# A change to a kernel

A Trainium2 kernel in Tile. Each change is traced through the code before it is run; then its result is given, and at the end why.

## The inputs

From the reference program:

~~~python
D_MODEL = 1024
BATCH = 1
SEQ = 1024
DEPTH = 1
DEC_BATCH = 8
DEC_SEQ = 8
PAST_LEN = 256
PAGE_SIZE = 128
RET_HEADS = 4
RET_DK = 128
RET_DV = 256
RET_QK = RET_HEADS * RET_DK
RET_V = RET_HEADS * RET_DV
RET_CHUNK = 128
ROPE_BASE = 10000.0
POOL_WINDOWS = (2, 4, 8, 16)
POOL_GROUPS = 4
POOL_GDIM = 128
POOL_WIDTH = POOL_GROUPS * POOL_GDIM
POOL_BUF = 15
NSA_HEADS = 8
NSA_KV_HEADS = 2
NSA_GROUP = NSA_HEADS // NSA_KV_HEADS
NSA_DH = 64
NSA_WIDTH = NSA_HEADS * NSA_DH
NSA_KV = NSA_KV_HEADS * NSA_DH
L_CMP = 32
L_SEL = 64
N_SEL = 16
WINDOW = 512
Q_BLOCK = 128
FORCE_SCORE = 1e4
N_BUCKETS = 32
MAX_DIST = 128
EPS = 1e-6
IN_SIZES = (RET_QK, RET_QK, RET_V, RET_V,
            POOL_WIDTH, POOL_WIDTH,
            NSA_WIDTH, NSA_KV, NSA_KV, NSA_KV, NSA_KV, NSA_KV, NSA_KV, 3 * NSA_HEADS, NSA_WIDTH,
            3 * D_MODEL)
D_IN = sum(IN_SIZES)
kernel_name = "hybrid_retention_pool_nsa_decoder_step"
~~~

The reference program's inputs, by name, type and shape:

~~~text
x_prompt: float32 [1, 1024, 1024]
x_sample: float32 [8, 8, 1024]
state_ret: float32 [1, 8, 4, 128, 256]
state_pool: float32 [1, 8, 15, 512]
cache_win: float32 [1, 8, 256, 2, 2, 64]
cache_cmp: float32 [1, 20, 128, 2, 2, 64]
cache_sel: float32 [1, 20, 128, 2, 2, 64]
page_table: int32 [8, 2]
norm_gain: float32 [1, 1024]
w_in: float32 [1, 1024, 8984]
w_pool: float32 [1, 4, 128, 128]
pool_scale: float32 [1, 512]
pe_cmp: float32 [1, 32, 2, 2, 64]
w_ck: float32 [1, 64, 64]
w_cv: float32 [1, 64, 64]
w_br_a: float32 [1, 1024, 1024]
w_br_b: float32 [1, 512, 1024]
w_br_c: float32 [1, 512, 1024]
w_out: float32 [1, 1024, 1024]
rel_bias: float32 [32, 8]
final_gain: float32 [1024]
~~~

## The kernel

This version passes the check below. Parts that the changes do not touch are left out, as marked.

~~~python
import math
from collections import deque
from contextlib import ExitStack
import numpy as np
import concourse.bass as bass
import concourse.tile as tile
from concourse import mybir
F32 = mybir.dt.float32
F16 = mybir.dt.float16
BF16 = mybir.dt.bfloat16
I32 = mybir.dt.int32
AF = mybir.ActivationFunctionType
ALU = mybir.AluOpType
PSUM = bass.MemoryType.PSUM
DRAM = bass.MemoryType.DRAM
P = 128
NTOK = 1088
NT = 9
NKT = 8
KSEG = ((0, 384), (384, 384), (768, 320))
N_EARLY = 2
NHL, NPT = 2, 2
LAG = 2
ND = (4,)*8
GA2 = 6
NSTAGE = 4
NEG = -1.0e30
CLAMP = -1.0e29
LOW = -3.0e38
LN_PS = math.log(1024.0)
LMIN = 1024.0e-30
WS = 64.0
IWS = 1.0 / 64.0
Y0 = 1040
NY = 2048
C_RET = 0
C_RG = 2048
C_PU = 3072
C_PG = 3584
C_NQ = 4096
C_KV = 4608
C_NG = 5400
C_MG = 5912
def _bucket(dist):
    n = np.maximum(dist, 0)
    nf = np.maximum(n, 1).astype(np.float32)
    large = 16 + (np.log(nf / np.float32(16)) / np.float32(math.log(8.0)) * np.float32(16)).astype(np.int32)
    return np.where(n < 16, n, np.minimum(large, 31))
def shape_constants():
    f32 = np.float32
    c = {}
    c["c_ident"] = np.eye(P, dtype=f32)
    a4 = np.zeros((P, 4), f32)
    a4[np.arange(P), np.arange(P) // 32] = 1.0 / 32
# ... lines 55 to 63 left out
    pos = np.concatenate([np.arange(1024), np.tile(256 + np.arange(8), 8)]).astype(f32)
# ... lines 65 to 92 left out
    c["c_pcnt"] = pc.astype(f32)
    return c
class Kern:
    def __init__(self, ctx, tc, d, stage=99):
        self.tc = tc
        self.nc = tc.nc
        self.d = d
        self.ctx = ctx
        self.stage = stage
        self.n = 0
        self.wq = tc.nc.sync
        self.post = None
    def nm(self, s):
        self.n += 1
        return f"{s}_{self.n}"
    def pool(self, es, name, bufs=1, space=None, side=None):
        kw = {"reuse_waits": "tile"}
        if space is not None:
            kw["space"] = space
        if side is not None:
            kw["side"] = side
        return es.enter_context(self.tc.tile_pool(name=name, bufs=bufs, **kw))
    def run(self):
        ctx = self.ctx
        right = ExitStack()
        self.setup(ctx)
        with ExitStack() as es:
            self.kvstore(es)
            with ExitStack() as e1:
                self.phase_kv(e1)
            rp = self.pool(right, "gate", side="right")
            self.ga = [rp.tile([P, GA2, 17, 2, 64], F16, name="ga")]
            self.gc = rp.tile([P, 4, 17, 2, 64], F16, name="gc")
            with ExitStack() as e1:
                sp = self.pool(e1, "attw", bufs=2)
                ps = self.pool(e1, "aps", bufs=1, space=PSUM)
                self.wq = self.nc.scalar
                deque(self.silu_c(sp, self.gc, C_NG, ps), 0)
                fill = self.silu_c(sp, self.ga[0], C_RG, ps)
                self.prompt_attention(sp, ps, fill)
                with self.tc.issue_after(self.after.ins):
                    deque(fill, 0)
                self.wq = self.nc.sync
        if GA2 < 8:
            self.ga.append(self.pool(right, "gate2", side="right").tile([P, 8 - GA2, 17, 2, 64], F16, name="ga2"))
        with ExitStack() as eo:
            self.smc = self.pool(eo, "smc")
            with ExitStack() as es:
                self.retention(es, self.pool(es, "rps", bufs=1, space=PSUM))
            self.gb = self.pool(right, "gbp", side="right").tile([P, 4, 17, 2, 64], F16, name="gb")
            with ExitStack() as es:
                ps = self.pool(es, "sps", bufs=1, space=PSUM)
                sp = self.pool(es, "smp", bufs=1)
                pool = self.pooling(es, ps)
                next(pool)
                self.sample_attention(sp, ps)
                next(pool, None)
        with ExitStack() as es:
            self.output(es, right)
        if self.post:
            self.post(self)
    def wsplit(self, hi, lo, raw):
        nc = self.nc
        nc.scalar.activation(hi, raw, AF.Copy, scale=WS)
        nc.vector.scalar_tensor_tensor(lo, raw, WS, hi, op0=ALU.mult, op1=ALU.subtract)
    def load_c(self, *srcs):
        nc = self.nc
        raw = self.wp.tile([P, 1024], F32, tag="raw", name=self.nm("raw"), bufs=2)
        o = 0
        for src in srcs:
            n = src.shape[0]
            self.wq.dma_start(raw[:, o:o + n].rearrange("p (k c) -> p k c", c=P),
                              src.rearrange("(k p) c -> p k c", p=P))
            o += n
        hi = self.wp.tile([P, 8, P], F16, tag="whi", name=self.nm("whi"), bufs=2)
        lo = self.wp.tile([P, 8, P], F16, tag="wlo", name=self.nm("wlo"), bufs=2)
        self.wsplit(hi.rearrange("p k c -> p (k c)"), lo.rearrange("p k c -> p (k c)"), raw)
        return hi, lo
    def load_t(self, pool, cols, tag, bufs, out=None, spare=(), between=None):
        nc = self.nc
        n = sum(x[1] for x in cols)
        hi, lo = out or [pool.tile([P, 8, n], F16, tag=tag + x, name=self.nm(tag + x), bufs=bufs) for x in "hl"]
        w = self.d["w_in"][0]
        for k in range(8):
            if between and k == 4:
                between()
            if 3 <= k < 3 + len(spare):
                raw = spare[k - 3]
            else:
                raw = self.wp.tile([P, 1024], F32, tag="raw", name=self.nm("raw"), bufs=2)
            o = 0
            for c0, m in cols:
                nc.sync.dma_start(raw[:, o:o + m], w[k * P:(k + 1) * P, c0:c0 + m])
                o += m
            self.wsplit(hi[:, k, :], lo[:, k, :], raw[:, :n])
        return hi, lo
    def proj_t(self, out, hi, lo, t, c0, n):
        nc = self.nc
        m = self.tm(t)
        if t == 8:
            return self.cols2(out, self.xh[:, :, 1024:NTOK], self.xl[:, :, 1024:NTOK], hi, lo, c0, n)
        for k in range(8):
            xh = self.xh[:, k, t * P:t * P + m]
            xl = self.xl[:, k, t * P:t * P + m]
            nc.tensor.matmul(out, xh, hi[:, k, c0:c0 + n], start=(k == 0), stop=False)
            nc.tensor.matmul(out, xh, lo[:, k, c0:c0 + n], start=False, stop=False)
            nc.tensor.matmul(out, xl, hi[:, k, c0:c0 + n], start=False, stop=(k == 7))
    def cols2(self, out, xh, xl, hi, lo, c0, n):
        nc = self.nc
        n2 = n // 2
        for k in range(8):
            for a, b, c in ((xh, hi, 0), (xh, lo, 1), (xl, hi, 2)):
                for s in range(2):
                    cs = slice(c0 + s * n2, c0 + s * n2 + n2)
                    nc.tensor.matmul(out[s * 64:s * 64 + 64, :n2], a[:, k, :], b[:, k, cs],
                                     start=(k == 0 and c == 0), stop=(k == 7 and c == 2), tile_position=(0, s * 64))
    def proj_c(self, out, hi, lo, s0, n, ks=range(8)):
        nc = self.nc
        for k in ks:
            xh = self.xh[:, k, s0:s0 + n]
            xl = self.xl[:, k, s0:s0 + n]
            nc.tensor.matmul(out, hi[:, k, :], xh, start=(k == 0), stop=False)
            nc.tensor.matmul(out, hi[:, k, :], xl, start=False, stop=False)
            nc.tensor.matmul(out, lo[:, k, :], xh, start=False, stop=(k == 7))
    def evac(self, out, c0, ps, n, m):
        nc = self.nc
        if m == P:
            nc.scalar.activation(out[:, c0:c0 + n], ps[:, :n], AF.Copy, scale=IWS)
            return
        for s in range(2):
            nc.scalar.activation(out[:64, c0 + s * (n // 2):c0 + (s + 1) * (n // 2)], ps[s * 64:s * 64 + 64, :n // 2],
                                 AF.Copy, scale=IWS)
    @staticmethod
    def tm(t):
        return 64 if t == 8 else P
    def setup(self, es):
        nc, d = self.nc, self.d
        self.cp = self.pool(es, "const")
        self.pp = self.pool(es, "persist")
        self.wp = self.pool(es, "wpipe")
        self.dr = self.pool(es, "scratch", space=DRAM)
        cp = self.cp
        self.ident = cp.tile([P, P], F32, name="ident")
        self.id16 = cp.tile([P, P], F16, name="id16")
        self.a4 = cp.tile([P, 4], F32, name="a4")
        self.half = cp.tile([P, 1], F32, name="half")
        nc.vector.memset(self.half, -0.5)
        self.xh = self.pp.tile([P, 8, NTOK], F16, name="xh")
        self.xl = self.pp.tile([P, 8, NTOK], F16, name="xl")
    def norm_tile(self, xp, ps, gain, t):
        nc, d = self.nc, self.d
        m = self.tm(t)
        x = xp.tile([P, 1024], F32, tag="x", name=self.nm("x"), bufs=2)
# ... lines 246 to 255 left out
        xs = xp.tile([P, 1024], F32, tag="xs", name=self.nm("xs"), bufs=2)
        ss = xp.tile([P, 2], F32, tag="ss", name=self.nm("ss"), bufs=2)
# ... lines 258 to 267 left out
        for q in range(2):
            tp = ps.tile([P, 4, P], F32, tag="tk", name=self.nm("tp"), bufs=2)
# ... lines 270 to 276 left out
    def rsqrt(self, out, ss, scale):
        nc = self.nc
        m = out.shape[0]
        nc.vector.tensor_scalar(out, ss, scale, 1e-6, op0=ALU.mult, op1=ALU.add)
        nc.gpsimd.tensor_tensor(out, out, self.half[:m], op=ALU.pow)
    def kvstore(self, es):
        self.ac = self.pool(es, "attc")
        ac = self.ac
        self.kst = ac.tile([P, 8, 1024], F16, name="kst")
        self.qst = ac.tile([P, 8, 1024], F16, name="qst")
        self.vst = ac.tile([P, 8, 2, 2, 2, 64], F16, name="vst")
        self.kcst = ac.tile([P, 2, 2, 32], F16, name="kcst")
        self.vbd = ac.tile([P, 2, 2, 4, 64], F16, name="vbd")
        self.lnb = ac.tile([P, 1], F32, name="lnb")
        self.tnear = ac.tile([P, 8, 256], F32, name="tnear")
        self.tcmp = ac.tile([P, 8, 60], F32, name="tcmp")
        self.cfar = ac.tile([P, 8], F32, name="cfar")
        self.gate = ac.tile([P, 8, 24], F32, name="gate")
        self.wmask = ac.tile([P, P], BF16, name="wmask")
        self.idb = ac.tile([P, P], BF16, name="idb")
        pp = self.pp
        self.kns = pp.tile([P, 4, 64], F16, name="kns")
        self.vns = pp.tile([P, 2, 2, 64], F16, name="vns")
        self.qsts = pp.tile([P, 2, 8, 8, 8], F16, name="qsts")
        self.gates = pp.tile([P, 4, 3], F32, name="gates")
        self.pm = pp.tile([P, 2], F32, name="pm")
        self.wckd = pp.tile([P, 2, 64], F32, name="wckd")
        self.wcvd = pp.tile([P, 64], F32, name="wcvd")
        self.btab = self.dr.tile([8, NY], F32, name="btab")
    def bias_tables(self, bp, ps):
        nc, d = self.nc, self.d
        rb = bp.tile([33, 32], F32, name="rb", bufs=1)
# ... lines 309 to 311 left out
        pt = ps.tile([P, 512], F32, tag="pj", name="btp", bufs=3)
        oh = []
        for s in range(4):
            oh.append(bp.tile([33, 512], F32, tag="oh", name=self.nm("oh"), bufs=4))
# ... lines 316 to 318 left out
        bt = bp.tile([P, 512], F32, name="bt", bufs=1)
# ... lines 320 to 322 left out
        wm = bp.tile([P, P], F32, name="wm", bufs=1)
# ... lines 324 to 327 left out
        cf = bp.tile([P, 8], F32, name="cf", bufs=1)
        nc.sync.dma_start(cf, d["rel_bias"][31:32, :].broadcast_to([P, 8]))
        nc.vector.tensor_scalar(self.cfar, cf, 8.0, None, op0=ALU.mult)
        for c in range(4):
            tr = bp.tile([P, 2, 256], F32, tag="tr", name=self.nm("tr"), bufs=1)
# ... lines 333 to 336 left out
        tcr = bp.tile([P, 8, 10], F32, name="tcr", bufs=1)
# ... lines 338 to 341 left out
    def cmp_weights(self, bp, ps):
        nc, d = self.nc, self.d
        pe = bp.tile([32, 256], F32, name="pe", bufs=1)
        nc.sync.dma_start(pe, d["pe_cmp"][0].rearrange("l a g d -> l (a g d)"))
        pt = ps.tile([P, 2], F32, tag="cm", name="pmps")
        for a in range(2):
            nc.tensor.matmul(pt[:, a:a + 1], pe[:, a * P:(a + 1) * P], self.a4[:32, 0:1], start=True, stop=True)
        nc.vector.tensor_copy(self.pm, pt)
        for g in range(2):
            for r in range(2):
                nc.sync.dma_start(self.wckd[g * 64:(g + 1) * 64, r, :], d["w_ck"][0])
            nc.sync.dma_start(self.wcvd[g * 64:(g + 1) * 64, :], d["w_cv"][0])
    def bt_ap(self, off, ap):
        b = self.btab[:, :]
        return bass.AP(tensor=b.tensor, offset=b.offset + off, ap=ap)
    def phase_kv(self, es):
# ... lines 358 to 362 left out
        gain = kp.tile([P, 1024], F32, name="gain", bufs=1)
        self.norm_tile(kp, ps, gain, 0)
        nq = [wk.tile([P, 8, 512], F16, name="nq" + x) for x in "hl"]
        spare = [x.rearrange("p k c -> p (k c)").bitcast(F32)[:, o:o + 1024] for x in nq for o in (0, 1024)]
        kh, kl = self.load_t(wk, [(C_KV, 792)], "kv", 1, spare=spare, between=lambda: self.norm_tile(kp, ps, gain, 1))
        cmt = kp.tile([P, 2, 32], F32, name="cmt", bufs=1)
# ... lines 369 to 383 left out
    def cmp_prompt(self, kp, ps, cmt):
        nc = self.nc
        nc.vector.memset(self.vbd, 0.0)
        cmr = kp.tile([P, 4, 32], F32, name="cmr", bufs=1)
        nc.vector.tensor_copy(cmr, cmt[:, 1:2, :].to_broadcast([P, 4, 32]))
        for g in range(2):
            gr = slice(g * 64, g * 64 + 64)
            kc = ps.tile([P, 32], F32, tag="kc", name=self.nm("kc"), bufs=2)
# ... lines 392 to 394 left out
            vc = ps.tile([P, 64], F32, tag="kc", name=self.nm("vc"), bufs=2)
# ... lines 396 to 400 left out
    def kv_tile(self, kp, bp, ps, kh, kl, cmt, t):
        nc, od = self.nc, self.d
        m = self.tm(t)
        kvz = kp.tile([P, 792], F32, tag="kvz", name=self.nm("kvz"), bufs=2)
        pa = ps.tile([P, 512], F32, tag="pj", name=self.nm("pj"), bufs=3)
        self.proj_t(pa, kh, kl, t, 0, 512)
        self.evac(kvz, 0, pa, 512, m)
        pb = ps.tile([P, 512], F32, tag="pj", name=self.nm("pj"), bufs=3)
# ... lines 409 to 424 left out
        kd = kp.tile([P, 2, 2, 2, 2, 64], F16, tag="kd", name=self.nm("kd"))
        for br in range(2):
# ... lines 427 to 434 left out
        tk = ps.tile([P, 8, P], F16, tag="tk", name=self.nm("tk"), bufs=2)
# ... lines 436 to 450 left out
        else:
            for br in range(2):
                vin = kvz[:64, 384 + 256 * br:512 + 256 * br].rearrange("p (g c) -> p g c", c=64)
                vo = self.vns[br * 64:br * 64 + 64]
                vt = kp.tile([64, 2, 2, 64], F16, tag="vt", name=self.nm("vt"))
# ... lines 456 to 458 left out
        ge = kp.tile([P, 24], F32, tag="ge", name=self.nm("ge"))
        nc.scalar.activation(ge[:m], kvz[:m, 768:792], AF.Exp, scale=-1.0)
        nc.vector.tensor_scalar(ge[:m], ge[:m], 1.0, None, op0=ALU.add)
        if t < 8:
            nc.vector.reciprocal(self.gate[:, t, :], ge)
            cmps = ps.tile([P, 2, 4], F32, tag="cm", name=self.nm("cm"))
# ... lines 465 to 469 left out
        else:
            gs = kp.tile([64, 24], F32, name="gs", bufs=1)
            nc.vector.reciprocal(gs, ge[:64])
            gsd = self.dr.tile([64, 24], F32, name="gsd")
# ... lines 474 to 483 left out
    def q_tile(self, kp, ps, qh, ql, t):
# ... lines 485 to 487 left out
        pq = ps.tile([P, 512], F32, tag="pj", name=self.nm("pj"), bufs=3)
        self.proj_t(pq, qh, ql, t, 0, 512)
        qs = kp.tile([P, 8, 2, 64], F16, tag="qs", name=self.nm("qs"))
# ... lines 491 to 495 left out
        else:
            qz = kp.tile([P, 1024], F32, tag="x", name="qz", bufs=2)[:64, :512]
# ... lines 498 to 500 left out
            qt = kp.tile([P, 8, 2, 64], F16, tag="qs", name=self.nm("qs"))
            nc.vector.tensor_tensor(qt[:64, :, 0, :], qz, qs[:64, :, 0, :], op=ALU.subtract)
        tq = ps.tile([P, 8, P], F16, tag="tk", name=self.nm("tq"), bufs=2)
        for h in range(8):
            nc.tensor.transpose(tq[:, h, :m], qs[:m, h].rearrange("p a c -> p (a c)"), self.id16[:m, :m])
        if t < 8:
            nc.scalar.copy(self.qst[:, :, rows], tq)
            return
        for h in range(8):
            nc.tensor.transpose(tq[:64, h, 64:], qt[:64, h, 0], self.id16[:64, :64])
# ... lines 511 to 513 left out
    def prompt_attention(self, sp, ps, fill):
        order = range(8)
        heads = [(i, g, r) for i in order for g in range(2) for r in range(4)]
        sc, pr, out, oc = {}, {}, None, {}
        quota = 0.0
        for n in range(64 + LAG):
            if n < 64:
                sc[n] = self.head_scores(*heads[n], sp, ps)
            if n >= LAG:
                i, g, r = heads[n - LAG]
                if r == 0:
                    self.o = ps.tile([P, 2, 4, 64], F32, tag="o", name=self.nm("o"))
                s, nm, l = sc.pop(n - LAG)
                self.head_values(i, g, r, s, pr.pop(n - LAG), self.o, sp, ps)
                if r == 1 and out:
                    self.head_out(*out, sp, ps)
                if r == 3:
# ... lines 531 to 534 left out
            if n < 64:
                i = heads[n][0]
                quota += -0.12121212121212122 * (i + 1 + min(i + 1, 5)) + 3
                with self.tc.issue_after(self.after.ins):
                    while quota >= 1:
                        next(fill, None)
                        quota -= 1
                if n % 8 == 3:
                    oc[i] = self.cmp_attention(i, sp, ps)
        self.head_out(*out, sp, ps)
    @staticmethod
    def cuts(i):
        return i + 1, min(i + 1, 5), max(0, i + 1 - ND[i])
    def head_probs(self, i, r, sc, sp):
        nc = self.nc
        s, nm, l = sc
        ns, nw, np_ = self.cuts(i)
        turned = [None, None]
        for br, c0, d0, c1 in ((1, ns, ns, ns + nw), (0, 0, np_, ns)):
            c0, d0, c1 = c0 * P, d0 * P, c1 * P
            w = c1 - d0
            cast = (False)
            if w:
                hl = sp.tile([P, (10, 2 * max(ND))[br == 0] * P], F16, tag=f"hl{br}", name=self.nm("hl"), bufs=NHL)
                if not cast:
                    nc.scalar.activation(hl[:, :w], s[:, d0:c1], AF.Exp, bias=nm[:, br:br + 1], scale=0.125)
            nc.scalar.activation(s[:, c0:c1], s[:, c0:c1], AF.Exp, bias=nm[:, br:br + 1], scale=0.125,
                                 accum_out=l[:, 0, br, r:r + 1])
            if w:
                if cast:
                    nc.vector.tensor_copy(hl[:, :w], s[:, d0:c1])
                nc.gpsimd.tensor_tensor(hl[:, w:2 * w], s[:, d0:c1], hl[:, :w], op=ALU.subtract)
                t = sp.tile([P, (10, 2 * max(ND))[br == 0], P], F16, tag=f"pt{br}", name=self.nm("pt"), bufs=NPT)
                nc.sync.dma_start_transpose(t[:, :2 * w // P], hl[:, :2 * w])
                turned[br] = t
        return turned
    def head_values(self, i, g, r, s, turned, o, sp, ps):
        nc = self.nc
# ... lines 573 to 576 left out
        for b0 in range(0, np_, 4):
            n = min(4, np_ - b0)
            tp = ps.tile([P, 4, P], F32, tag="tr", name=self.nm("tp"), bufs=2)
            for b in range(n):
                nc.tensor.transpose(tp[:, b, :], s[:, (b0 + b) * P:(b0 + b + 1) * P], self.ident)
            ph = sp.tile([P, 4, P], F16, tag="ph", name=self.nm("ph"))
            pl = sp.tile([P, 4, P], F16, tag="pl", name=self.nm("pl"))
# ... lines 584 to 592 left out
    def cmp_attention(self, i, sp, ps):
        nc = self.nc
        rows = slice(i * P, i * P + P)
        s = ps.tile([P, 8, 32], F32, tag="s", name=self.nm("sc"), bufs=3)
# ... lines 597 to 600 left out
        sc = sp.tile([P, 8, 32], F32, tag="sc", name=self.nm("sc"), bufs=1)
        r0 = 28 - 4 * i
        nc.vector.tensor_tensor(sc, s, self.tcmp[:, :, r0:r0 + 32], op=ALU.add)
        st = sp.tile([P, 4, 8], F32, tag="st", name=self.nm("st"))
# ... lines 605 to 610 left out
        tp = ps.tile([P, 2, P], F32, tag="tr", name=self.nm("tp"), bufs=2)
        for g in range(2):
            nc.tensor.transpose(tp[:, g, :], sc[:, 4 * g:4 * g + 4, :].rearrange("p h c -> p (h c)"), self.ident)
        pc = sp.tile([P, 2, 2, P], F16, tag="pc", name=self.nm("pc"), bufs=1)
        nc.scalar.copy(pc[:, 0], tp)
        nc.vector.tensor_tensor(pc[:, 1], tp, pc[:, 0], op=ALU.subtract)
        o = ps.tile([P, 8, 64], F32, tag="tr", name=self.nm("oc"), bufs=2)
# ... lines 618 to 621 left out
        oc = sp.tile([P, 8, 64], F32, tag="oc", name=self.nm("oc"), bufs=1)
        nc.vector.tensor_tensor(oc, o, st[:, 3, :, None].to_broadcast([P, 8, 64]), op=ALU.mult)
        return oc
    def norm_gates(self, out, l, tmp, gate):
        nc = self.nc
        nc.vector.tensor_scalar(tmp, l, LMIN, None, op0=ALU.max)
        nc.vector.reciprocal(tmp, tmp)
        nc.vector.tensor_tensor(out, tmp, gate, op=ALU.mult)
    def head_scores(self, i, g, r, sp, ps):
# ... lines 631 to 639 left out
        s = sp.tile([P, 1664], F32, tag="S", name=self.nm("S"), bufs=3)
        st = sp.tile([P, 8], F32, tag="hst", name=self.nm("hst"), bufs=4)
        pn = ps.tile([P, 2, 256], F32, tag="s", name=self.nm("pn"), bufs=3)
        for br in range(2):
# ... lines 644 to 649 left out
        for br in range(2):
# ... lines 651 to 653 left out
        if far_w:
            pw = ps.tile([P, 512], F32, tag="s", name=self.nm("pw"), bufs=3)
# ... lines 656 to 661 left out
        for c in range(nfs):
            n = min(512, far_s - 512 * c)
            pf = ps.tile([P, 512], F32, tag="s", name=self.nm("pf"), bufs=3)
# ... lines 665 to 669 left out
        nm = sp.tile([P, 2], F32, tag="nm", name=self.nm("nm"), bufs=4)
        nc.vector.tensor_scalar(nm, st[:, 0:2], -0.125, LN_PS, op0=ALU.mult, op1=ALU.add)
        if r == 0:
            self.l = sp.tile([P, 3, 2, 4], F32, tag="l", name=self.nm("l"), bufs=4)
        return s, nm, self.l
    def far(self, out, in_, cf, m_in, m_out):
        self.nc.vector.tensor_scalar(out, in_, cf, m_in, op0=ALU.add, op1=ALU.max, accum_out=m_out)
    def head_norm(self, i, g, o, l, oc, sp):
        nc = self.nc
        gt = self.gate[:, i, 8:24].rearrange("p (b h) -> p b h", h=8)[:, :, 4 * g:4 * g + 4]
        self.norm_gates(l[:, 2], l[:, 0], l[:, 1], gt)
        ob = sp.tile([P, 2, 4, 64], F32, tag="ob", name=self.nm("ob"), bufs=1)
        f = l[:, 2].rearrange("p b h -> p (b h)")[:, :, None].to_broadcast([P, 8, 64])
        nc.vector.tensor_tensor(ob.rearrange("p b h c -> p (b h) c"), o.rearrange("p b h c -> p (b h) c"), f,
                                op=ALU.mult)
        nc.gpsimd.tensor_tensor(ob[:, 0], ob[:, 0], oc[:, 4 * g:4 * g + 4, :], op=ALU.add)
        nc.gpsimd.tensor_tensor(ob[:, 0], ob[:, 0], ob[:, 1], op=ALU.add)
        return ob
    def head_out(self, i, g, ob, sp, ps):
        nc = self.nc
        tp = ps.tile([P, 2, P], F32, tag="tr", name=self.nm("to"), bufs=2)
        for jj in range(2):
            nc.tensor.transpose(tp[:, jj, :], ob[:, 0, 2 * jj:2 * jj + 2, :].rearrange("p h c -> p (h c)"), self.ident)
        self.gated(self.gc, slice(2 * g, 2 * g + 2), slice(2 * i, 2 * i + 2), tp, sp)
    def gated(self, dst, js, cs, src, pool):
# ... lines 695 to 697 left out
        t = pool.tile([P, nj, ncs * 64], F32, tag="gtmp", name=self.nm("gtmp"))
# ... lines 699 to 711 left out
    def silu_c(self, sp, dst, c0, ps):
# ... lines 713 to 717 left out
        for j in range(nj):
# ... lines 719 to 721 left out
            for s0, n in KSEG:
                pj = ps.tile([P, 512], F32, tag="pj", name=self.nm("pj"), bufs=2)
# ... lines 724 to 727 left out
                th = sp.tile([P, 384], F32, tag="th", name=self.nm("th"), bufs=1)
# ... lines 729 to 732 left out
    def sample_prep(self, rp, ps):
        nc, d, sc = self.nc, self.d, self.smc
        ptab = rp.tile([P, 16], I32, name="ptab", bufs=1)
        pt = d["page_table"]
        nc.sync.dma_start(ptab, bass.AP(tensor=pt.tensor, offset=pt.offset, ap=[[0, P], [1, 16]]))
        idx = sc.tile([P, 16], I32, name="idx")
# ... lines 739 to 742 left out
        self.tcs = tcs = sc.tile([P, 256], F32, name="tcs")
        self.tnw = tnw = sc.tile([P, 4, 64], F32, name="tnw")
        self.tcc = tcc = sc.tile([P, 4, 64], F32, name="tcc")
        nc.vector.memset(tnw, NEG)
        nc.vector.memset(tcc, NEG)
        tr = rp.tile([P, 272], F32, name="sbr", bufs=1)
# ... lines 749 to 765 left out
        cmts = rp.tile([P, 2, 64], F32, name="cmts", bufs=1)
        raws = {}
        for c in range(18):
            if c < 16:
                raws[c] = rp.tile([P, 256], F32, tag="craw", name=self.nm("craw"), bufs=3)
                self.gather(raws[c], "cache_cmp", c)
            if c >= 2:
                raw = raws.pop(c - 2)
                cm = ps.tile([P, 2, 4], F32, tag="sa", name=self.nm("cms"), bufs=2)
# ... lines 775 to 780 left out
        self.kcs = kcs = sc.tile([P, 2, 64], F16, name="kcs")
        kch = sc.tile([P, 2, 64], F16, name="kch")
        self.vcs = vcs = sc.tile([64, 2, 2, 64], F16, name="vcs")
        for g in range(2):
            gr = slice(g * 64, g * 64 + 64)
            kc = ps.tile([P, 64], F32, tag="sa", name=self.nm("kc"), bufs=2)
# ... lines 787 to 790 left out
            vc = ps.tile([64, 64], F32, tag="sa", name=self.nm("vc"), bufs=2)
# ... lines 792 to 795 left out
    def gather(self, out, name, c):
        rows = self.d[name][0].rearrange("n p a g c -> (n p) (a g c)")
        self.nc.gpsimd.indirect_dma_start(out=out, out_offset=None, in_=rows,
                                          in_offset=bass.IndirectOffsetOnAxis(ap=self.sidx[:, c:c + 1], axis=0))
    def sample_attention(self, sp, ps):
# ... lines 801 to 804 left out
        gt = sp.tile([P, 4, 64], F32, name="sgt")
        for tt in range(4):
            raws = []
            for b in range(2):
                bb = 2 * tt + b
                raw = sp.tile([P, 2, 2, 256], F32, tag="sraw", name=self.nm("sraw"), bufs=4)
# ... lines 811 to 814 left out
            vs = sp.tile([P, 2, 2, 2, 2, 2, 64], F16, tag="svs", name=self.nm("svs"))
            ks = sp.tile([P, 2, 2, 2, 256], F16, tag="sks", name=self.nm("sks"))
            for b in range(2):
                kd = sp.tile([P, 4, 2, 2, 64], F16, tag="skd", name=self.nm("skd"))
# ... lines 819 to 823 left out
                tk = ps.tile([P, 8, P], F16, tag="sa", name=self.nm("stk"), bufs=2)
# ... lines 825 to 833 left out
            s1 = ps.tile([P, 2, 256], F32, tag="sb", name=self.nm("s1"), bufs=2)
            s2 = ps.tile([P, 3, 64], F32, tag="sb", name=self.nm("s2"), bufs=2)
# ... lines 836 to 847 left out
            s = sp.tile([P, 704], F32, tag="sS", name=self.nm("sS"))
            st = sp.tile([P, 24], F32, tag="sst", name=self.nm("sst"))
# ... lines 850 to 869 left out
            ta = ps.tile([P, 4, P], F32, tag="st", name=self.nm("ta"), bufs=1)
            for c in range(4):
                nc.tensor.transpose(ta[:, c, :], s[:, c * P:(c + 1) * P], self.ident)
            tb = ps.tile([P, 2, P], F32, tag="st", name=self.nm("tb"), bufs=1)
            nc.tensor.transpose(tb[:, 0, :], s[:, 512:640], self.ident)
            nc.tensor.transpose(tb[:64, 1, :], s[:, 640:704], self.ident)
            ph = sp.tile([P, 6, P], F16, tag="sph", name=self.nm("sph"))
            pl = sp.tile([P, 6, P], F16, tag="spl", name=self.nm("spl"))
# ... lines 878 to 882 left out
            o = ps.tile([P, 2, 64], F32, tag="sb", name=self.nm("so"), bufs=2)
# ... lines 884 to 895 left out
            oc = sp.tile([P, 2, 64], F32, tag="soc", name=self.nm("soc"))
            nc.vector.tensor_reduce(oc[:, 0, :], o.rearrange("p a c -> p c a"), axis=mybir.AxisListType.X, op=ALU.add)
            nc.vector.tensor_copy(oc[:, 1, :], oc[:, 0, :])
            to = ps.tile([P, 2, 8, 8], F32, tag="st", name=self.nm("sto"), bufs=1)
# ... lines 900 to 908 left out
    def retention(self, es, ps):
# ... lines 910 to 916 left out
        rope = rc.tile([P, 9, 2, P], F32, name="rope")
        nc.sync.dma_start(rope[:, 0:8], d["c_rope"][0:1024].rearrange("(t p) a c -> p t a c", p=P))
        nc.sync.dma_start(rope[:64, 8], d["c_rope"][1024:1088])
        mt = rc.tile([P, 4, P], F32, name="mt")
        nc.sync.dma_start(mt, d["c_mt"])
        mts = rc.tile([64, 4, 64], F32, name="mts")
        nc.sync.dma_start(mts, d["c_mts"])
        rv = rc.tile([P, 2, 2, 4], F32, name="rv")
        nc.sync.dma_start(rv, d["c_rv"])
        c2 = rc.tile([P, 2, 4], F32, name="c2")
        nc.vector.tensor_tensor(c2, rv[:, :, 0, :], rv[:, :, 0, :], op=ALU.mult)
        nc.vector.tensor_scalar(c2, c2, 1.0 / 256, None, op0=ALU.mult)
        seq = rc.tile([64, 4], F32, name="seq")
        nc.sync.dma_start(seq, d["c_seq"])
        seq16 = rc.tile([64, 4], F16, name="seq16")
        nc.vector.tensor_copy(seq16, seq)
        qm = rc.tile([P, 2, 8, 32], F16, name="qm")
        nc.vector.memset(qm, 0.0)
        am = rc.tile([64, 2, P], F16, name="amp")
# ... lines 936 to 942 left out
        for n in range(len(steps) + NSTAGE):
            z = None
            if n < len(steps):
                h, t = steps[n]
                z = ps.tile([P, 512], F32, tag="pj", name=self.nm("z"), bufs=2)
# ... lines 948 to 958 left out
    def early_gates(self, sp, ps):
        nc = self.nc
        self.egd = self.dr.tile([N_EARLY, P, NTOK], F32, name="egd")
        for e in range(N_EARLY):
            hi, lo = self.load_c(self.d["w_in"][0][:, C_MG + e * P:C_MG + (e + 1) * P])
            for s0, n in KSEG:
                pj = ps.tile([P, 512], F32, tag="pj", name=self.nm("eg"), bufs=2)
                self.proj_c(pj[:, :n], hi, lo, s0, n)
                th = sp.tile([P, 384], F32, tag="th", name=self.nm("th"), bufs=1)
                nc.scalar.activation(th[:, :n], pj[:, :n], AF.Tanh, scale=1.0 / 128)
                nc.sync.dma_start(self.egd[e, :, s0:s0 + n], th[:, :n])
    def ga_at(self, j):
        return (self.ga[0], j) if j < GA2 else (self.ga[1], j - GA2)
    def ret_tile(self, rp, ps, h, t, z, env):
# ... lines 973 to 977 left out
        rot = rp.tile([P, 2, P], F32, tag="rot", name=self.nm("rot"))
        r2 = rp.tile([P, 2, P], F32, tag="r2", name=self.nm("r2"), bufs=1)
# ... lines 980 to 985 left out
        vh = rp.tile([P, 256], F16, tag="vh", name=self.nm("vh"), bufs=3)
        vl = rp.tile([P, 256], F16, tag="vl", name=self.nm("vl"), bufs=3)
# ... lines 988 to 990 left out
        else:
            v32 = rp.tile([64, 256], F32, tag="v32", name=self.nm("v32"), bufs=1)
# ... lines 993 to 995 left out
        tp = ps.tile([P, 2, P], F32, tag="tr", name=self.nm("rtp"), bufs=2)
        for a in range(2):
            nc.tensor.transpose(tp[:, a, :m], rot[:m, a], self.ident[:m, :m])
        qh = rp.tile([P, 2, P], F16, tag="qh", name=self.nm("qh"), bufs=3)
        ql = rp.tile([P, 2, P], F16, tag="ql", name=self.nm("ql"), bufs=3)
        nc.scalar.copy(qh[:, :, :m], tp[:, :, :m])
        nc.vector.tensor_tensor(ql[:, :, :m], tp[:, :, :m], qh[:, :, :m], op=ALU.subtract)
        kh = rp.tile([P, P], F16, tag="kh", name=self.nm("kh"), bufs=3)
        kl = rp.tile([P, P], F16, tag="kl", name=self.nm("kl"), bufs=3)
# ... lines 1005 to 1009 left out
        at = ps.tile([P, P], F32, tag="sa", name=self.nm("at"), bufs=2)
        self.mm3(at[:m, :m], (qh[:, 1, :m], ql[:, 1, :m]), (qh[:, 0, :m], ql[:, 0, :m]), True, True)
        am = rp.tile([P, P], F32, tag="am", name=self.nm("am"))
        mask = mts[:, h, :] if t == 8 else mt[:, h, :]
        nc.vector.tensor_tensor(am[:m, :m], at[:m, :m], mask, op=ALU.mult)
        if t < 8:
            ah = rp.tile([P, P], F16, tag="ah", name=self.nm("ah"))
            al = rp.tile([P, P], F16, tag="al", name=self.nm("al"))
# ... lines 1018 to 1029 left out
        o = ps.tile([P, 256], F32, tag="sb", name=self.nm("ro"), bufs=2)
# ... lines 1031 to 1037 left out
        st = rp.tile([P, 4], F32, tag="rst", name=self.nm("rst"), bufs=4)
        ob = rp.tile([P, 256], F32, tag="ob", name=self.nm("ob"), bufs=3)
# ... lines 1040 to 1047 left out
    def padded(x):
        return x.rearrange("p (j x) -> p j x", x=32)[:, :, 0:16].rearrange("p j (f t) -> p j f t", t=8)
    def ret_out(self, rp, ps, h, t, ob, st):
        nc = self.nc
        nc.vector.tensor_scalar(ob, ob, st[:, 2:3], None, op0=ALU.mult)
        to = ps.tile([P, 2, P], F32, tag="tr", name=self.nm("rto"), bufs=2)
        for a in range(2):
            nc.tensor.transpose(to[:, a], ob[:, a * P:(a + 1) * P], self.ident)
        if t == 8:
            src = [self.padded(to[:, a]).rearrange("p j f t -> p f j t") for a in range(2)]
        else:
            src = to
        ga, j = self.ga_at(2 * h)
        self.gated(ga, slice(j, j + 2), slice(2 * t, 2 * t + self.tm(t) // 64), src, rp)
    def mm3(self, out, lhs, rhs, start, stop):
        nc = self.nc
        nc.tensor.matmul(out, lhs[0], rhs[0], start=start, stop=False)
        nc.tensor.matmul(out, lhs[0], rhs[1], start=False, stop=False)
        nc.tensor.matmul(out, lhs[1], rhs[0], start=False, stop=stop)
    def ret_state(self, rp, ps, h, t, state, k, v, gd):
        nc = self.nc
        pu = ps.tile([P, 256], F32, tag="sb", name=self.nm("ru"), bufs=2)
        self.mm3(pu, k, v, True, True)
        s = rp.tile([P, 256], F32, tag="S", name=self.nm("S"))
# ... lines 1072 to 1078 left out
        sh = rp.tile([P, 256], F16, tag="Sh", name=self.nm("Sh"))
        sl = rp.tile([P, 256], F16, tag="Sl", name=self.nm("Sl"))
# ... lines 1081 to 1083 left out
    def ret_load(self, rp, h, c):
        x = rp.tile([P, 2, 256], F32, tag="s0", name=self.nm("s0"), bufs=4)
        self.nc.sync.dma_start(x, self.d["state_ret"][0, 2 * c:2 * c + 2, h].rearrange("b k e -> k b e"))
        return x
    def ret_split(self, rp, x):
        xh = rp.tile([P, 2, 256], F16, tag="s0h", name=self.nm("s0h"))
        xl = rp.tile([P, 2, 256], F16, tag="s0l", name=self.nm("s0l"))
        self.nc.scalar.copy(xh, x)
        self.nc.vector.tensor_tensor(xl, x, xh, op=ALU.subtract)
        return xh, xl
    def ret_sample(self, rp, ps, h, o, qm, qh, ql, k, v, seq16, g8, states, split):
# ... lines 1095 to 1099 left out
        for f in range(2):
            r = slice(32 * f, 32 * f + 32)
            km = rp.tile([96, 4, P], F16, tag="km", name=self.nm("km"))
            vm = rp.tile([96, 256], F16, tag="vm", name=self.nm("vm"))
# ... lines 1104 to 1115 left out
            for c in range(2):
                b0 = 4 * f + 2 * c
                pu = ps.tile([P, 2, 256], F32, tag="sa", name=self.nm("su"), bufs=2)
# ... lines 1119 to 1122 left out
    def pooling(self, es, ps):
        nc, d = self.nc, self.d
        bp = self.pool(es, "plc")
        wp = self.pool(es, "plw", bufs=2)
        wpl = bp.tile([P, 4, P], F32, name="wpl")
        nc.sync.dma_start(wpl, d["w_pool"][0].rearrange("g c e -> c g e"))
        psc = bp.tile([P, 4], F32, name="psc")
# ... lines 1130 to 1132 left out
        pcnt = bp.tile([P, 4, 16], F32, name="pcnt")
        nc.sync.dma_start(pcnt, d["c_pcnt"])
        sb = bp.tile([120, 512], F32, name="sb")
        nc.sync.dma_start(sb, d["state_pool"][0].rearrange("b s c -> (b s) c"))
        op = bp.tile([15, 512], F32, name="op")
        os_ = bp.tile([120, 512], F32, name="os")
# ... lines 1139 to 1148 left out
    def pool_sums(self, g, wp, ps, pcnt, sb, op, os_):
        nc, d = self.nc, self.d
        w = 2 << g
        hi, lo = self.load_c(d["w_in"][0][:, C_PU + g * P:C_PU + g * P + P]) if g else self.wpu
        ue = wp.tile([P, 1040], F32, tag="ue", name=self.nm("ue"))
        us = wp.tile([P, 8, 23], F32, tag="us", name=self.nm("us"))
        nc.vector.memset(ue[:, 0:16], 0.0)
        for s0, n in KSEG:
            pj = ps.tile([P, 512], F32, tag="pj", name=self.nm("pj"), bufs=2)
# ... lines 1158 to 1163 left out
        tb = ps.tile([P, P], F32, tag="pl", name=self.nm("ptb"), bufs=1)
        nc.tensor.transpose(tb[:, :120], sb[:, g * P:(g + 1) * P], self.ident[:120, :120])
        nc.vector.tensor_copy(us[:, :, 0:15], tb[:, :120].rearrange("p (b s) -> p b s", s=15))
        tl = wp.tile([P, 135], F32, tag="tl", name=self.nm("tl"), bufs=1)
        nc.vector.tensor_copy(tl[:, :120].rearrange("p (b s) -> p b s", s=15), us[:, :, 8:23])
        nc.vector.tensor_copy(tl[:, 120:], ue[:, 1025:1040])
        t1 = ps.tile([P, P], F32, tag="pl", name=self.nm("pt1"), bufs=1)
        nc.tensor.transpose(t1[:120], tl[:, :120], self.ident)
        nc.vector.tensor_copy(os_[:, g * P:(g + 1) * P], t1[:120])
        t2 = ps.tile([P, P], F32, tag="pl", name=self.nm("pt2"), bufs=1)
# ... lines 1174 to 1176 left out
        while sh < w:
            nx = wp.tile([P, 1040], F32, tag="win", name=self.nm("win"))
            nxs = wp.tile([P, 8, 23], F32, tag="wins", name=self.nm("wins"))
# ... lines 1180 to 1183 left out
        dd = wp.tile([P, NTOK], F32, tag="dd", name=self.nm("dd"), bufs=2)
# ... lines 1185 to 1191 left out
    def pool_gate(self, g, wp, ps, wpl, psc, dd):
        nc, d = self.nc, self.d
        hi, lo = self.load_c(d["w_in"][0][:, C_PG + g * P:C_PG + g * P + P])
        for s0, n in KSEG:
            pj = ps.tile([P, 512], F32, tag="pj", name=self.nm("pj"), bufs=2)
            self.proj_c(pj[:, :n], hi, lo, s0, n)
            th = wp.tile([P, 384], F32, tag="th", name=self.nm("th"), bufs=1)
            nc.scalar.activation(th[:, :n], pj[:, :n], AF.Tanh, scale=1.0 / 128)
            nc.vector.scalar_tensor_tensor(th[:, :n], th[:, :n], 1.0, pj[:, :n], op0=ALU.add, op1=ALU.mult)
            y = ps.tile([P, 384], F32, tag="pl", name=self.nm("y"), bufs=1)
# ... lines 1202 to 1208 left out
    def output(self, es, right):
# ... lines 1210 to 1212 left out
        mh = mp.tile([P, 8, NTOK], F16, name="mh")
        ml = mp.tile([P, 8, NTOK], F16, name="ml")
        woh = mp.tile([P, 8, 1024], F16, name="woh")
        wol = mp.tile([P, 8, 1024], F16, name="wol")
        w = d["w_in"][0]
        with ExitStack() as e:
            wk = self.pool(e, "mwk", bufs=2)
            for j in range(8):
                cj = slice(j * P, (j + 1) * P)
                acc = [wk.tile([P, 384], F32, tag=f"acc{s}", name=self.nm("acc"), bufs=1) for s in range(3)]
                wb = None
                for br in range(3):
                    early = br == 0 and j < N_EARLY
                    if not early:
                        gh, gl = self.load_c(w[:, C_MG + br * 1024 + j * P:C_MG + br * 1024 + (j + 1) * P])
# ... lines 1228 to 1235 left out
                    for si, (s0, n) in enumerate(KSEG):
                        sg = wk.tile([P, 384], F32, tag="sg", name=self.nm("sg"))
                        if early:
                            nc.sync.dma_start(sg[:, :n], self.egd[j, :, s0:s0 + n])
                        else:
                            pg = ps.tile([P, 512], F32, tag="pg", name=self.nm("pg"), bufs=4)
                            self.proj_c(pg[:, :n], gh, gl, s0, n)
                            nc.scalar.activation(sg[:, :n], pg[:, :n], AF.Tanh, scale=1.0 / 128)
                        pb = ps.tile([P, 512], F32, tag="pb", name=self.nm("pb"), bufs=4)
                        cs = slice(s0 // 64, (s0 + n) // 64)
                        for q, k in enumerate(ks):
                            a, e = src(q)
                            bh, bl = a[:, e, cs, 0, :], a[:, e, cs, 1, :]
                            nc.tensor.matmul(pb[:, :n], wb[0][:, k], bh, start=(q == 0), stop=False)
                            nc.tensor.matmul(pb[:, :n], wb[0][:, k], bl, start=False, stop=False)
                            nc.tensor.matmul(pb[:, :n], wb[1][:, k], bh, start=False, stop=(q == len(ks) - 1))
                        dst = acc[si] if br == 0 else sg
                        nc.vector.scalar_tensor_tensor(dst[:, :n], sg[:, :n], 1.0, pb[:, :n],
# ... lines 1254 to 1256 left out
                        if br == 2:
                            nc.scalar.activation(mh[:, j, s0:s0 + n], acc[si][:, :n], AF.Copy, scale=1.0 / 128)
                            nc.vector.scalar_tensor_tensor(ml[:, j, s0:s0 + n], acc[si][:, :n], 1.0 / 128,
                                                           mh[:, j, s0:s0 + n], op0=ALU.mult, op1=ALU.subtract)
        right.close()
        for k in range(8):
            raw = self.wp.tile([P, 1024], F32, tag="raw", name=self.nm("raw"), bufs=2)
            nc.sync.dma_start(raw, d["w_out"][0][k * P:(k + 1) * P, :])
            self.wsplit(woh[:, k], wol[:, k], raw)
        yp = self.pool(es, "yp", bufs=2)
        gain = yp.tile([P, 1024], F32, name="fgain", bufs=1)
# ... lines 1268 to 1271 left out
        for t in (0, 1, 2, 3, 4, 5, 6, 8, 7):
            m = self.tm(t)
            rows = slice(t * P, t * P + P)
            x = yp.tile([P, 1024], F32, tag="x", name=self.nm("x2"))
            nc.sync.dma_start(x[:m], xsamp if t == 8 else d["x_prompt"][0, rows, :])
            y = yp.tile([P, 1024], F32, tag="y", name=self.nm("y"))
            st = yp.tile([P, 6], F32, tag="yst", name=self.nm("yst"))
            cuts = ((0, 512), (512, 320), (832, 192)) if t == 7 else ((0, 512), (512, 512))
            for q, (c0, n) in enumerate(cuts):
                cq = slice(c0, c0 + n)
                py = ps.tile([P, 512], F32, tag="pg", name=self.nm("py"), bufs=4)
                if t == 8:
                    self.cols2(py, mh[:, :, 1024:], ml[:, :, 1024:], woh, wol, c0, n)
                    y8 = yp.tile([64, 512], F32, tag="y8", name=self.nm("y8"), bufs=1)
                    self.evac(y8, 0, py, n, m)
                    nc.vector.tensor_tensor(x[:m, cq], x[:m, cq], y8, op=ALU.add)
                else:
                    for k in range(8):
                        a, b = mh[:, k, rows], ml[:, k, rows]
                        nc.tensor.matmul(py[:, :n], a, woh[:, k, cq], start=(k == 0), stop=False)
                        nc.tensor.matmul(py[:, :n], a, wol[:, k, cq], start=False, stop=False)
                        nc.tensor.matmul(py[:, :n], b, woh[:, k, cq], start=False, stop=(k == 7))
                    nc.vector.scalar_tensor_tensor(x[:, cq], py[:, :n], IWS, x[:, cq], op0=ALU.mult, op1=ALU.add)
                nc.scalar.activation(y[:m, cq], x[:m, cq], AF.Square, accum_out=st[:m, q:q + 1])
# ... lines 1296 to 1302 left out
            for q in range(2):
                cq = slice(q * 512, q * 512 + 512)
                if t == 7 and q:
                    nc.scalar.activation(y[:, cq], x[:, cq], AF.Copy, scale=r)
                else:
# ... lines 1308 to 1310 left out
OUTS = [
# ... lines 1312 to 1318 left out
INS = ["x_prompt", "x_sample", "state_ret", "state_pool", "cache_win", "cache_cmp", "cache_sel", "page_table",
       "norm_gain", "w_in", "w_pool", "pool_scale", "pe_cmp", "w_ck", "w_cv", "w_br_a", "w_br_b", "w_br_c",
       "w_out", "rel_bias", "final_gain"]
def kernel(**inputs):
# ... lines 1323 to 1327 left out
    d = {k: nc.dram_tensor(k, a.shape, mybir.dt.from_np(a.dtype), kind="ExternalInput").ap()
         for k, a in arrays.items()}
    for name, shape in OUTS:
        d[name] = nc.dram_tensor(name, shape, F32, kind="ExternalOutput").ap()
# ... lines 1332 to 1337 left out
~~~

## The check

Each version is built for the chip and then run in the instruction-level simulator with its race detector on. The run must end, and the outputs must be finite and agree with the reference within bounds. A version can fail by a data race, a semaphore race, a deadlock, NaN or inf, wrong values, a read of memory that it has not written, or a refusal by the build. The simulator fills memory that was never written with NaN and refuses most reads of bytes that still belong to an earlier tile. Tile gives a tile its slot at its first write; tiles of one tag take their slots in the order in which the code first writes them, while other ready work may be reordered; a deadlock over slots is found when the kernel is built.

## Change 1, to the kernel above

~~~diff
--- before.py
+++ after.py
@@ -101,6 +101,7 @@
         self.stage = stage
         self.n = 0
         self.wq = tc.nc.sync
+        self.wn, self.wp3 = {}, None
         self.post = None
     def nm(self, s):
         self.n += 1
@@ -133,6 +134,7 @@
                 with self.tc.issue_after(self.after.ins):
                     deque(fill, 0)
                 self.wq = self.nc.sync
+        self.wp3 = self.pool(right, "wpipe3", side="right")
         if GA2 < 8:
             self.ga.append(self.pool(right, "gate2", side="right").tile([P, 8 - GA2, 17, 2, 64], F16, name="ga2"))
         with ExitStack() as eo:
@@ -151,21 +153,26 @@
             self.output(es, right)
         if self.post:
             self.post(self)
+    def wtile(self, shape, dtype, tag):
+        n = self.wn[tag] = self.wn.get(tag, -1) + 1
+        if self.wp3 and n % 3 == 2:
+            return self.wp3.tile(shape, dtype, tag=tag, name=self.nm(tag), bufs=1)
+        return self.wp.tile(shape, dtype, tag=tag, name=self.nm(tag), bufs=2)
     def wsplit(self, hi, lo, raw):
         nc = self.nc
         nc.scalar.activation(hi, raw, AF.Copy, scale=WS)
         nc.vector.scalar_tensor_tensor(lo, raw, WS, hi, op0=ALU.mult, op1=ALU.subtract)
     def load_c(self, *srcs):
         nc = self.nc
-        raw = self.wp.tile([P, 1024], F32, tag="raw", name=self.nm("raw"), bufs=2)
+        raw = self.wtile([P, 1024], F32, "raw")
         o = 0
         for src in srcs:
             n = src.shape[0]
             self.wq.dma_start(raw[:, o:o + n].rearrange("p (k c) -> p k c", c=P),
                               src.rearrange("(k p) c -> p k c", p=P))
             o += n
-        hi = self.wp.tile([P, 8, P], F16, tag="whi", name=self.nm("whi"), bufs=2)
-        lo = self.wp.tile([P, 8, P], F16, tag="wlo", name=self.nm("wlo"), bufs=2)
+        hi = self.wtile([P, 8, P], F16, "whi")
+        lo = self.wtile([P, 8, P], F16, "wlo")
         self.wsplit(hi.rearrange("p k c -> p (k c)"), lo.rearrange("p k c -> p (k c)"), raw)
         return hi, lo
     def load_t(self, pool, cols, tag, bufs, out=None, spare=(), between=None):
@@ -179,7 +186,7 @@
             if 3 <= k < 3 + len(spare):
                 raw = spare[k - 3]
             else:
-                raw = self.wp.tile([P, 1024], F32, tag="raw", name=self.nm("raw"), bufs=2)
+                raw = self.wtile([P, 1024], F32, "raw")
             o = 0
             for c0, m in cols:
                 nc.sync.dma_start(raw[:, o:o + m], w[k * P:(k + 1) * P, c0:c0 + m])
@@ -534,7 +541,7 @@
                 pr[n - 1] = self.head_probs(i, r, sc[n - 1], sp)
             if n < 64:
                 i = heads[n][0]
-                quota += -0.12121212121212122 * (i + 1 + min(i + 1, 5)) + 3
+                quota += -0.09090909090909091 * (i + 1 + min(i + 1, 5)) + 3
                 with self.tc.issue_after(self.after.ins):
                     while quota >= 1:
                         next(fill, None)
@@ -553,7 +560,7 @@
         for br, c0, d0, c1 in ((1, ns, ns, ns + nw), (0, 0, np_, ns)):
             c0, d0, c1 = c0 * P, d0 * P, c1 * P
             w = c1 - d0
-            cast = (False)
+            cast = (br == 1)
             if w:
                 hl = sp.tile([P, (10, 2 * max(ND))[br == 0] * P], F16, tag=f"hl{br}", name=self.nm("hl"), bufs=NHL)
                 if not cast:
@@ -1259,8 +1266,9 @@
                             nc.vector.scalar_tensor_tensor(ml[:, j, s0:s0 + n], acc[si][:, :n], 1.0 / 128,
                                                            mh[:, j, s0:s0 + n], op0=ALU.mult, op1=ALU.subtract)
         right.close()
+        self.wp3 = None
         for k in range(8):
-            raw = self.wp.tile([P, 1024], F32, tag="raw", name=self.nm("raw"), bufs=2)
+            raw = self.wtile([P, 1024], F32, "raw")
             nc.sync.dma_start(raw, d["w_out"][0][k * P:(k + 1) * P, :])
             self.wsplit(woh[:, k], wol[:, k], raw)
         yp = self.pool(es, "yp", bufs=2)
~~~

### Trace

1. The hunks in order.
 - `__init__`: adds `self.wn` (counter per tag) and `self.wp3 = None`.
 - `run`: opens a pool "wpipe3" on the right side after the attention block, before "gate2".
 - `wtile`: a new allocator. Trips with n % 3 == 2 go to `wp3` with bufs=1 when it is open, the others to `wp` with bufs=2.
 - `load_c`, `load_t`: "raw", "whi", "wlo" now come from `wtile`.
 - `prompt_attention`: the quota coefficient goes from -4/33 to -1/11.
 - `head_probs`: `cast` goes from False to `(br == 1)`, touching `hl1`, `s` and the engine that writes `hl`.
 - `output`: `self.wp3 = None` after `right.close()`, and "raw" through `wtile`.

2. Names. `wtile` reads `self.wn` and `self.wp3`, both set in `__init__` before `run`. `self.wp` is set in `setup`. `setup` precedes `phase_kv`, the first printed `load_t` user. `if self.wp3` takes the truth of a pool object. A pool without `__len__` or `__bool__` is true; the page text shows no such method. If it were false, `wp` would serve every tile, as before. Either way the code runs.

3. Pool order on the right side. `right` is an ExitStack: "gate" opened first, then "wpipe3", "gate2" (GA2 = 6 < 8, so it opens), then "gbp". `right.close()` exits in reverse: gbp, gate2, wpipe3, gate. A stack order holds on the right side. The left side keeps its own order, const, persist, wpipe, then phase pools.

4. Space. wpipe3 holds per partition: raw 1024 × 4 = 4096 bytes, whi 8 × 128 × 2 = 2048, wlo 2048, so 8192 bytes in all. It lives from after attention until `right.close()`. In that span the right side has ga 6·17·2·64·2 = 26112, gc 4·17·128·2 = 17408, gate2 2·17·128·2 = 8704, gb 17408: 69632 bytes, plus 8192 = 77824.

 The left side has persist xh and xl, 8·1088·2 = 17408 each, 34816; the rest of persist roughly kns 512, vns 512, qsts 2·512·2 = 2048, small ones, wckd 512, wcvd 256. wpipe: 2·8192 = 16384. const about 800. That is about 56 KB.

 In `output`: mh and ml 17408 each, woh and wol 16384 each, 67584; acc 3·1536 = 4608; sg 2·1536 = 3072; wb tiles sit in left-out lines. The sum is about 56000 + 77824 + 67584 + 7680 = 209088 plus wb, against about 208 KiB = 212992. wb is in left-out lines. For br 0 it holds eight k blocks at one j, which `load_c(*srcs)` in `wp` could supply, since `load_c` takes several sources and returns [P, 8, P] tiles. Then there is no extra pool cost. This needs bytes.

5. The output sum in bytes.
 - const: ident 512, id16 256, a4 16→32, half 4→32: 832.
 - persist: xh, xl 34816; kns 4·64·2 = 512; vns 512; qsts 2·512·2 = 2048; gates 48→64; pm 8→32; wckd 512; wcvd 256: 38752.
 - wpipe: 16384. Total 55968.
 - right: 77824.
 - output mp: 67584.
 - mwk: acc 4608 + sg 3072 = 7680.

 The sum is 209056. About 3,800 bytes are left. That is within 5 KiB, and the left-out lines 1210 to 1212, 1228 to 1235 and 1254 to 1256 could add tiles. Later `yp` (x 2·4096, y 8192, gain 4096, y8 2048) opens after `right.close()` has released 77824 bytes and mwk has closed, so it fits. The total is printed within the limit, with unseen lines left.

6. Retention and small pools. In `retention` the left has 55968 plus smc and rc; right 26112 + 17408 + 8192 + 8704 = 60416. rope 9·2·128·4 = 9216, mt 2048 and the ret tiles are modest: z weights `load_t` for a head of 512 columns as hl, 2·8192 per buffer. Possibly 33 KB for two buffers. The total comes near 212,000 bytes. In pooling and sample attention: 55968 + 77824 = 133792; sample tiles with bufs 1 except sraw 4·4096 = 16384, svs 2·2·2·2·2·64·2 = 4096, sks 4096, skd 2048, s 2816, sph/spl 1536 each, sgt 1024: about 34 KB. Pooling: ue 2·4160, us 2·736, win 2·4160, wins 1472, dd 2·4352, th 1536, tl 540, wpl 2048, sb, op, os 2048 each: about 38 KB. smc small, a few KB. The total of about 210 KB in decimal bytes, roughly 207000 to 210000, is again close to 212992, though the left-out tiles prevent an exact total.

7. Rotation of slots. Does a tile live longer under `wtile` than its slot permits? With wp open only, tags use two slots in code order. With wp3, n sequence 0,1,2: wp, wp, wp3. If each of wp's slots is reused after two wp tiles, a tile's slot returns after three loads rather than two; wp3's returns after exactly three. Each slot then spans at least the old two loads. A switch at an arbitrary n: if the first n after opening is 2 mod 3, it goes to wp3 and the next to wp, still fine. At `self.wp3 = None`, tiles fall back on wp. Holding: `self.wpu`, loaded at the end of `retention`, is held until the first `next(pool)`; no other weights load in between. With three slots there is more room, not less. No deadlock arises from this.

 Does the counter per tag split hi and lo apart? whi and wlo increment together in `load_c`; raw increments also in `load_t`. Each tag is independent, so different pools for raw and whi do no harm.

8. The cast hunk. For br = 1, w = c1 − d0 = nw·P, since d0 = c0 = ns. The exponential writes `s[:, c0:c1]` in place with `accum_out`, reading raw `s` before. Before the change, hl's Exp read the unexponentiated `s[:, d0:c1]` first, then the in-place Exp followed. Now with cast, the first ACT op is skipped, Exp writes s, then `nc.vector.tensor_copy(hl[:, :w], s[:, d0:c1])` reads exp values as F32 and rounds to F16. Same values. Range d0:c1 equals c0:c1, so every read element is exponentiated. Then gpsimd subtracts `s − hl` into `hl[:, w:2w]`, after the copy. All in SBUF, legal for VectorE and GpSimd. fp16 range: LN_PS bias makes the top 1024, finite. The first write of hl moves to VectorE; the order of tags in code is the same, hl then t. For br = 0 nothing changes.

9. Quota. Trip i=0: 3 − 2/11 = 2.818 instead of 2.758. i=7: 3 − 13/11 = 1.818 against 1.424. `fill` advances faster; `next(fill, None)` tolerates an exhausted generator, and `deque(fill, 0)` drains the rest. Fill writes ga under its own tags "pj" and "th"; the order of steps is unchanged in kind. The weights fetched in `fill` use wp only, as wp3 is still None. The generator's consumers come later, in retention.

10. Weighing. The cast, quota and slot rotation close. The one risk is space: about 4 KiB remains by the printed sums in `output`, with unseen tiles, and the attention phase gains nothing. The size of 8192 bytes looks chosen to fit the remaining room. The riskiest new access is the copy into `hl[:, :w]`, closed by the in-place `AF.Exp` line ahead of it over the same columns. A pass is forecast, with a refusal over space as the alternative.

Verdict before the run: it passes the check (chance of passing: 77 in 100).

### Result

The version passed the check.

## Why change 1 passed

A near version was refused by the build:

~~~text
AssertionError: assertion failed: !self.released
  line 1341, in kernel: Kern(ctx, tc, d).run()
  line 153, in run: self.output(es, right)
  line 1270, in output: raw = self.wtile([P, 1024], F32, "raw")
  line 159, in wtile: return self.wp3.tile(shape, dtype, tag=tag, name=self.nm(tag), bufs=1)
~~~

From that version to this one:

~~~diff
--- before.py
+++ after.py
@@ -1267,4 +1267,5 @@
                                                            mh[:, j, s0:s0 + n], op0=ALU.mult, op1=ALU.subtract)
         right.close()
+        self.wp3 = None
         for k in range(8):
             raw = self.wtile([P, 1024], F32, "raw")
~~~

The place that could most easily break is the weight loop of `output`. `self.wp3` is entered on the `right` ExitStack, so `right.close()` exits that pool, while `wtile` still chooses it whenever `if self.wp3 and n % 3 == 2` holds. The loop after the close calls `self.wtile([P, 1024], F32, "raw")` eight times in a row, and each call raises the "raw" count by one. Any three successive counts include one with `n % 3 == 2`, so a live `self.wp3` reference would certainly be used.

The near version differs only in lacking `self.wp3 = None` after `right.close()`. Its message, `assertion failed: !self.released`, comes from `return self.wp3.tile(...)`, called from that loop. The rule, stated by the message, is that a released pool refuses a new tile. With the reference cleared, `wtile` falls through to `self.wp`, opened on the outer `ctx` in `setup` and still open.

The cast hunk also holds: for `br == 1`, `c0` equals `d0`, so the in-place Exp has written every column that `tensor_copy` reads.

The near version never became a program, so nothing about a chip is shown, and the simulator pass settles nothing there.

The trace in hindsight. The forecast was right. Step 7 touches the deciding line ("At `self.wp3 = None`, tiles fall back on wp") but does not say what the line prevents, and step 10 calls the cast copy the riskiest new access. Step 10 is false in "The one risk is space": a `tile()` on the pool that `right.close()` releases was a second risk, certain to be refused without the reset.

The result settles the space doubt of steps 5 and 6: the build found room. The 209056 bytes of step 5 recount correctly. The near message also settles step 2: it comes from inside the `if self.wp3` branch, so the pool is true. Step 10's "looks chosen to fit" was a guess.

To carry over. When a helper keeps a reference to a pool opened on an ExitStack, follow each later call past that stack's `close()` and check that the reference is cleared first, since Tile's build refuses a tile from a released pool.
